# A change to a kernel

A Trainium2 kernel in raw Bass for eight cores. Each change is traced through the code before it is run; then its result is given, and at the end why.

## The inputs

From the reference program:

~~~python
D_MODEL = 1024
BATCH = 1
SEQ = 1024
DEPTH = 1
CHUNK = 64
EPS = 1e-6
SSM_HEADS = 16
SSM_HEAD_DIM = 64
SSM_WIDTH = SSM_HEADS * SSM_HEAD_DIM
SSM_GROUPS = 2
D_STATE = 128
SSM_CONV = 4
XBC_WIDTH = SSM_WIDTH + 2 * SSM_GROUPS * D_STATE
ATTN_HEADS = 16
KV_HEADS = 4
HEAD_DIM = 64
ATTN_WIDTH = ATTN_HEADS * HEAD_DIM
KV_WIDTH = KV_HEADS * HEAD_DIM
WINDOW = 128
WINDOW_CHUNKS = WINDOW // CHUNK
ROPE_DIMS = HEAD_DIM // 4
ROPE_THETA = 500000.0
MIX_WIDTH = SSM_WIDTH + ATTN_WIDTH
IN_WIDTH = SSM_WIDTH + XBC_WIDTH + SSM_HEADS + ATTN_WIDTH + 2 * KV_WIDTH
D_FF = 2816
FFN_CONV = 3
kernel_name = 'hymba_ssd_swa_sink_convglu_block'
_drawn_inputs = setup_inputs
def setup_inputs(seed: int = 0) -> dict:
    key = jax.random.key(seed)
    ks = jax.random.split(key, 20)
    f32 = jnp.float32
    x = jax.random.normal(ks[0], (BATCH, SEQ, D_MODEL), f32)
    offset = jax.random.randint(ks[1], (BATCH, 1), 0, 1024) * CHUNK
    positions = (offset + jnp.arange(SEQ)[None, :]).astype(jnp.int32)
    norm_mix = 1.0 + 0.02 * jax.random.normal(ks[2], (DEPTH, D_MODEL), f32)
    w_in = jax.random.normal(ks[3], (DEPTH, D_MODEL, IN_WIDTH), f32) * D_MODEL ** -0.5
    conv_w = jax.random.normal(ks[4], (DEPTH, SSM_CONV, XBC_WIDTH), f32) * SSM_CONV ** -0.5
    conv_b = 0.02 * jax.random.normal(ks[5], (DEPTH, XBC_WIDTH), f32)
    dt0 = jnp.exp(jax.random.uniform(ks[6], (DEPTH, SSM_HEADS), f32, np.log(1e-3), np.log(1e-1)))
    dt_bias = dt0 + jnp.log(-jnp.expm1(-dt0))
    a_log = jnp.log(jax.random.uniform(ks[7], (DEPTH, SSM_HEADS), f32, 1.0, 16.0))
    d_skip = 1.0 + 0.1 * jax.random.normal(ks[8], (DEPTH, SSM_HEADS), f32)
    ssm_norm = 1.0 + 0.02 * jax.random.normal(ks[9], (DEPTH, SSM_WIDTH), f32)
    q_norm = 1.0 + 0.02 * jax.random.normal(ks[10], (DEPTH, HEAD_DIM), f32)
    k_norm = 1.0 + 0.02 * jax.random.normal(ks[11], (DEPTH, HEAD_DIM), f32)
    sinks = 0.5 * jax.random.normal(ks[12], (DEPTH, ATTN_HEADS), f32)
    w_out = jax.random.normal(ks[13], (DEPTH, MIX_WIDTH, D_MODEL), f32) * MIX_WIDTH ** -0.5
    norm_ffn = 1.0 + 0.02 * jax.random.normal(ks[14], (DEPTH, D_MODEL), f32)
    w_ffn_in = jax.random.normal(ks[15], (DEPTH, D_MODEL, 2 * D_FF), f32) * D_MODEL ** -0.5
    ffn_conv_w = jax.random.normal(ks[16], (DEPTH, FFN_CONV, D_FF), f32) * FFN_CONV ** -0.5
    ffn_conv_b = 0.02 * jax.random.normal(ks[17], (DEPTH, D_FF), f32)
    w_ffn_out = jax.random.normal(ks[18], (DEPTH, D_FF, D_MODEL), f32) * D_FF ** -0.5
    return {'x': x, 'positions': positions, 'norm_mix': norm_mix, 'w_in': w_in,
            'conv_w': conv_w, 'conv_b': conv_b, 'dt_bias': dt_bias, 'a_log': a_log,
            'd_skip': d_skip, 'ssm_norm': ssm_norm, 'q_norm': q_norm, 'k_norm': k_norm,
            'sinks': sinks, 'w_out': w_out, 'norm_ffn': norm_ffn, 'w_ffn_in': w_ffn_in,
            'ffn_conv_w': ffn_conv_w, 'ffn_conv_b': ffn_conv_b, 'w_ffn_out': w_ffn_out}
def setup_inputs(seed=0):
    import zlib
    import numpy as np
    out = dict(_drawn_inputs(seed))
    spreads = {}
    factors = {'norm_mix': 2.829,
     'conv_b': 2.997,
     'ssm_norm': 4.523,
     'q_norm': 8.0,
     'k_norm': 8.0,
     'sinks': 8.0,
     'norm_ffn': 4.507,
     'ffn_conv_b': 6.382,
     'd_skip': 40.526}
    for name, (base, spread) in spreads.items():
        noise = np.random.default_rng([zlib.crc32(name.encode()), seed]).standard_normal(out[name].shape)
        drawn = base * np.exp(spread * noise) if base else spread * noise
        out[name] = __import__('jax').numpy.asarray(drawn.astype(out[name].dtype))
    for name, factor in factors.items():
        out[name] = (out[name] * factor).astype(out[name].dtype)
    return out
~~~

## The kernel

This version passes the check below. Parts that the changes do not touch are left out, as marked.

~~~python
import itertools
from contextlib import ExitStack
import numpy as np
import concourse.bass as bass
from concourse import mybir
F32 = mybir.dt.float32
F32R = mybir.dt.float32r
I32 = mybir.dt.int32
ACT = mybir.ActivationFunctionType
ALU = mybir.AluOpType
AX = mybir.AxisListType
NCORES = 8
P = 128
L = 1024
# ... lines 15 to 19 left out
SSM_H, SSM_P, SSM_G, STATE, SSM_CONV = 16, 64, 2, 128, 4
SSM_W = SSM_H * SSM_P
Q_H, KV_H, HD, CHUNK = 16, 4, 64, 64
GRP = Q_H // KV_H
ROPE = HD // 4
# ... lines 25 to 29 left out
KV0 = Q0 + Q_H * HD
D_FF = 2816
NF = D_FF // P
FFN_CONV = 3
BIG = 1e30
OWN = L // NCORES
HALO = FFN_CONV - 1
NE = OWN + HALO
E0 = L - NE
KEY0 = L - 2 * P
NKEY = L - KEY0
QPAD = 8
NQ, QC0 = OWN + QPAD, L - OWN - QPAD
CC0 = E0 - 4
NC_ = L - CC0
NCH = 256
NCHUNK = L // NCH
PRE_T = KEY0 // P
NBX = 2 * SSM_G + NK
EARLY_SLOTS = 8
SLOTS = 18
LOW_ROW = 32
SPREAD = LOW_ROW + SSM_H
GROUP = 4
NG = -(-NF // GROUP)
WIDTH = [min(GROUP, NF - g * GROUP) * P for g in range(NG)]
VALUES = [(g, i) for g in range(NG) for i in range(WIDTH[g] // P)]
# ... lines 57 to 62 stand in the diff
        FFN_ORDER.append(("gate", _f))
    if _f == DOWN_LAG + 1:
        FFN_ORDER.append(("down", 0))
    if _f + GROUP < NF:
        FFN_ORDER.append(("value", _f + GROUP))
    if _f > DOWN_LAG:
# ... lines 69 to 75 stand in the diff
UNITS = WINDOWS + BLOCKS + LATE_WINDOWS + [("attn", m) for m in range(NK)] + [("ssm", m) for m in range(NK)] + FFN_ORDER
UNIT = {name: n for n, name in enumerate(UNITS)}
NU = len(UNITS)
U_OUT = UNIT["attn", 0]
SPLIT = [UNIT[name] for name in BLOCKS] + [UNIT[name] for name in FFN_ORDER if name[0] != "gate"]
SPLIT_NO = {UNITS[u]: n for n, u in enumerate(SPLIT)}
NBUF = 3
def buf(n):
    return n % 2 if n < NB else (n - NB) % NBUF
NB = len(BLOCKS)
VEC, _n = {}, 0
for _name, _w in (("g_mix", NK), ("g_ffn", NK), ("g_ssm", NK), ("conv_w", NBX * SSM_CONV), ("conv_b", NBX), ("ffn_w", NF * FFN_CONV),
                  ("ffn_b", NF), ("gq", 1), ("gq_pair", 1), ("gk", 1), ("gk_pair", 1), ("dskip", NK), ("valid", NT), ("inv_freq", 1),
                  ("sink", 8), ("sink_halo", 1), ("dt_bias", SSM_H), ("a_log", SSM_H), ("key_mask", CHUNK)):
    VEC[_name] = slice(_n, _n + _w)
    _n += _w
NVEC = _n
CST, _n = {}, 0
for _name, _w in (("ident", P), ("ones", P), ("upto", P), ("after", P), ("half", 2), ("cap6", NE), ("cap7", NE), ("fold", SSM_H)):
    CST[_name] = slice(_n, _n + _w)
    _n += _w
NCST = _n
# ... lines 98 to 106 left out
    def link(self, ins, meanwhile=lambda: None):
# ... lines 108 to 111 left out
def over(ap, n):
    return ap.unsqueeze(1).to_broadcast([ap.shape[0], n, ap.shape[1]])
def each(ap, n):
    return ap.unsqueeze(2).to_broadcast([ap.shape[0], ap.shape[1], n])
def share(nc, ctx, *groups):
    size = lambda group: sum(-(-int(np.prod(shape[1:])) // 8) * 8 for _, shape, _ in group)
# ... lines 118 to 127 left out
def build():
# ... lines 129 to 133 left out
    pos_d = dram_in("pos", [P, NKEY], I32)
# ... lines 135 to 140 left out
    sb = lambda name, shape, dt=F32: ctx.enter_context(nc.sbuf_tensor(name, shape, dt))
    sem = lambda name: ctx.enter_context(nc.semaphore(name))
# ... lines 143 to 149 left out
    own = share(nc, ctx, [("qT", [P, 8 * NQ], F32), ("kT", [P, 2, NKEY], F32), ("vt", [P, 3, KV_H * HD], F32)],
                [("rs_e0", [P, NE], F32), ("rs_e1", [P, NE], F32), ("x_ext_sb", [P, NK, NE], F32)])
    qT, kT, vt, xn = (own[n] for n in ("qT", "kT", "vt", "x_ext_sb"))
# ... lines 153 to 169 left out
    ones_r, key_mask = sb("ones_r", [P, P], F32R), sb("key_mask", [P, CHUNK], F32R)
    scan_size = 2 * NT * P + 2 * 4 * NE + 2 * 2 * NE
    late = share(nc, ctx, [("x_sb", [P, NCHUNK, NK, NCH], F32)],
                 [("qraw", [P, 8 * NQ], F32), ("turns", [P, 2, NKEY], F32), ("ksq", [P, 2, NKEY], F32),
                  ("k_wide", [P, 8, HD], F32), ("cconv", [P, 2, NE], F32), ("rest_of_scan", [P, scan_size // 4], F32),
                  ("rest", [P, 2, NKEY], F32), ("kswap", [P, 2, NKEY], F32), ("qsq", [P, 8 * NQ], F32),
                  ("qswap", [P, 8 * NQ], F32)],
# ... lines 177 to 179 left out
    x_sb, aT, probT, turns, ksq, k_wide, cconv, rest, qraw, kswap, qsq, qswap = (
        late[n] for n in ("x_sb", "aT", "probT", "turns", "ksq", "k_wide", "cconv", "rest", "qraw", "kswap", "qsq", "qswap"))
    xall, W, Ce, prob = ([late[f"{n}{i}"] for i in range(2)] for n in ("xall", "W", "Ce", "prob"))
    three = share(nc, ctx,
# ... lines 184 to 189 left out
                  + [(f"vsb{n}", [P, GROUP * P], F32) for n in range(2)])
# ... lines 191 to 196 left out
    kraw, vraw = (before_b[:, n * 2 * NKEY:(n + 1) * 2 * NKEY].rearrange("p (m t) -> p m t", m=2) for n in range(2))
    posi, dtT = S[:, 0:NKEY].bitcast(I32), conv[1]
    wave, ang = (S[:, NKEY:3 * NKEY].rearrange("p (w t) -> p w t", w=2), S[:, 3 * NKEY:])
    spins = cb[:, :, :, :].rearrange("p g t n -> p (g t n)")[:, 0:2 * NKEY].rearrange("p (w t) -> p w t", w=2)
    craw = before_b[:, 4 * NKEY:4 * NKEY + 2 * NC_].rearrange("p (m t) -> p m t", m=2)
    x_sq = [sq.rearrange("p (k t) -> p k t", k=NK) for sq in (flat3(zy)[:, 0:NK * NCH], three["conv"][:, :, :].rearrange("p a b -> p (a b)"))]
    k_wave, q_wave = turns, rest[:, :, 0:NQ]
# ... lines 204 to 214 left out
    psum = lambda name, banks: ctx.enter_context(nc.psum_tensor(name, [P, banks, 512], F32))
    pa, pt, pu = psum("ps_proj", 4), psum("ps_turn", 2), psum("ps_attn", 2)
    ident, ones, upto, after, half, fold = (cst[:, CST[n]] for n in ("ident", "ones", "upto", "after", "half", "fold"))
# ... lines 218 to 223 left out
    chunk_cols = lambda i: slice(chunk(i) * NCH, (chunk(i) + 1) * NCH)
    h_chunk = lambda i, part, ks: hT[:, ks, part, chunk_cols(i)]
    h_full = x_sb[:, chunk(0)]
    k_half = [slice(0, NK // 2), slice(NK // 2, NK)]
# ... lines 228 to 231 left out
    marks = flat(pa[:, 2:, :]).rearrange("p (n c) -> p n c", c=P)
    heads_out = pa[:, 2, :]
    v_tiles = flat(pu[:, :, :]).rearrange("p (n c) -> p n c", c=P)
    k_sums_ps = pu[:, 1, NCH:NCH + 8]
    q_sums_ps = pu[:, 0, 8 * QPAD:8 * QPAD + 17]
    pair_bank = lambda p: pa[:, p % 4 if p < NPAIR else (p - NPAIR) % 2, :]
    decay_ps = pu[:, 1, 0:2 * NE]
    stat_cols = [slice(16, 17), slice(0, 8), slice(8, 16)]
    sink_of = [vec[:, VEC["sink_halo"]], vec[:, VEC["sink"]], vec[:, VEC["sink"]]]
    nsink_of = [nsink[:, 8:9], nsink[:, 0:8], nsink[:, 0:8]]
    part_q = [QPAD, CHUNK, CHUNK]
    part_at = [0, 8 * QPAD, 8 * QPAD + 8 * CHUNK]
    part_cols = lambda a: slice(part_at[a], part_at[a] + 8 * part_q[a])
    by_block = lambda ap, a: ap.rearrange("p (b q) -> p b q", q=part_q[a])
    part_wave = lambda a, w: over(q_wave[:, w, a and QPAD + (a - 1) * CHUNK:QPAD + a * CHUNK], 8)
    prob_of = [prob[1][:, 0:1, :], prob[0][:, :, :], prob[1][:, :, :]]
    marks_of = [marks[:, 0:1, :], marks, marks]
# ... lines 249 to 266 left out
    rest_sums, ones_set, later_done = sem("rest_sums"), sem("ones_set"), sem("later_done")
# ... lines 268 to 294 left out
    with ctx, nc.Block() as block:
        @block.sync
        def _(sp):
# ... lines 298 to 310 left out
            def swap_halves(dst, src, landed):
                for head in (0, HD):
                    for to, at in ((head, head + RH), (head + RH, head)):
                        sp.dma_start(dst[to:to + RH], src[at:at + RH]).then_inc(landed, 16)
# ... lines 315 to 328 left out
            for u in range(EARLY_SLOTS, NU):
# ... lines 330 to 333 left out
                if u == UNIT["z", 0]:
# ... lines 335 to 338 left out
                    swap_halves(qswap, qraw, q_swapped)
                unit(u)
            for n in range(2):
                cols = slice(n * 512, (n + 1) * 512)
# ... lines 343 to 346 left out
        def _(act):
            def split_hi(n):
                wait_raw(act, SPLIT[n])
                if PRIOR[n] is not None:
                    act.wait_ge(split_used, PRIOR[n] + 1)
                nc.scalar.activation(w_hi[buf(n)][:, :], raw[slot(SPLIT[n])][:, :], ACT.Copy).then_inc(w_hi_done, 1)
            def square_x(i):
                if i >= 2:
                    act.wait_ge(x_summed, i - 1)
                for h in range(2):
                    act.wait_ge(x_in[i + 1 if i else h], 16)
                    src = x_sb[:, chunk(i), k_half[h]] if i else first_half(h)
                    nc.scalar.activation(x_sq[i % 2][:, k_half[h]], src, ACT.Square).then_inc(x_squared, 1)
# ... lines 360 to 375 left out
            def gained(dst, src, gain, k, sem_):
                nc.scalar.activation(dst[:, k, :], src[:, k, :], ACT.Copy, scale=one(gain, k)).then_inc(sem_, 1)
# ... lines 378 to 380 left out
            def exps(a):
                cs = stat_cols[a]
                act.wait_ge(ntop_done, a + 1)
                for n in range(cs.stop - cs.start):
                    c = slice(cs.start + n, cs.start + n + 1)
                    nc.scalar.activation(prob_of[a][:, n, :], marks_of[a][:, n, :], ACT.Exp, bias=ntop[:, c], scale=q_rs[:, c], accum_out=row_sum[:, c])
                nc.scalar.activation(sink_exp[:, cs], sink_arg[:, cs], ACT.Exp).then_inc(exp_done, 1)
            def copy_probT(a):
                act.wait_ge(prob_turned, a + 1)
                n = 1 if a == 0 else 8
                nc.scalar.activation(probT[:, 0:n, :], marks[:, 0:n, :], ACT.Copy).then_inc(probT_done, 1)
# ... lines 392 to 418 left out
            def conv_gate(f):
# ... lines 420 to 422 left out
                nc.scalar.activation(cv[f % 2][:, :], gate_sb[f % 2][:, HALO:], ACT.Identity, bias=one("ffn_b", f),
# ... lines 424 to 427 left out
            def hidden_high(f):
                act.wait_ge(hidf_done, f + 1)
                if f >= DOWN_LAG:
                    act.wait_ge(split_used, SPLIT_NO["down", f - DOWN_LAG] + 1)
                nc.scalar.activation(hid[f % DOWN_LAG][:, 0], hidf[f % 2][:, :], ACT.Copy).then_inc(hid_hi, 1)
            def h2_high(m):
                nc.scalar.activation(h2s[:, m, 0, :], xn[:, m, HALO:], ACT.Copy, scale=one("g_ffn", m)).then_inc(h2_hi, 1)
            def copy_value(g):
                act.wait_ge(split_used, SPLIT_NO["value", max(v for v in range(NF) if VALUES[v][0] == g)] + 1)
                if g >= 2:
                    act.wait_ge(value_turned, g - 1)
                nc.scalar.activation(vsb[g % 2][:, 0:WIDTH[g]], pa[:, 2 + g % 2, 0:WIDTH[g]], ACT.Copy).then_inc(value_copied, 1)
# ... lines 440 to 457 left out
            split_hi(0)
            x_root(3)
            split_hi(1)
# ... lines 461 to 463 left out
            for b in range(2 + NK):
# ... lines 465 to 473 left out
                if b == 1:
                    act.wait_ge(v_turned, 1)
                    nc.scalar.activation(vt[:, :, :], flat(pu[:, :, :])[:, 0:3 * KV_H * HD].rearrange("p (r c) -> p r c", r=3), ACT.Copy).then_inc(v_done, 1)
                    act.wait_ge(c_conv, 1)
                    nc.scalar.activation(CT[:, :, :], cconv[:, :, :], ACT.Silu).then_inc(c_silu, 1)
                if b == 3:
                    wait_used(act, UNIT["q", 7])
                    nc.scalar.activation(qsq[:, :], qraw[:, :], ACT.Square).then_inc(q_sq, 1)
                if b in (5, 7, 9):
                    copy_probT((b - 5) // 2)
                if b == 2:
                    act.wait_ge(rest_sums, 1)
                    nc.scalar.activation(t4[:, 0:PRE_T, :], pa[:, 2, 0:PRE_T * SSM_H].rearrange("p (t h) -> p t h", h=SSM_H), ACT.Exp).then_inc(r_exp, 1)
# ... lines 487 to 489 left out
                if b + 2 < NB:
                    split_hi(b + 2)
# ... lines 492 to 503 left out
            nc.scalar.activation(zr, zr, ACT.Silu).then_inc(z_silu, 1)
            copy_state(7)
            for n, ks in enumerate((range(NK - 1), range(NK - 1, NK))):
                act.wait_ge(gated, n + 1)
                for k in ks:
                    gained(mixS, yv, "g_ssm", k, mixS_done)
                nc.scalar.activation(zr[:, ks.start:ks.stop, :], yv[:, ks.start:ks.stop, :], ACT.Square).then_inc(y_sq, 1)
            split_hi(NB)
            token_root(0)
            for m in range(NK):
                act.wait_ge(xn_done, m + 1)
                gained(h2, xn, "g_ffn", m, h2_done)
                nc.scalar.activation(zr[:, m, :], xn[:, m, :], ACT.Square).then_inc(xn_sq, 1)
                h2_high(m)
                if m in (1, 3):
                    split_hi(NB + (m + 1) // 2)
            token_root(1)
            copy_xnT(0)
            copy_xnT(1)
            split_hi(NB + 3)
            conv_gate(0)
            split_hi(NB + 4)
            copy_value(0)
# ... lines 527 to 535 stand in the diff
                if f == 2:
                    act.wait_ge(rs_turned, 1)
                    nc.scalar.activation(token_rs[:, :], rs_ps[:, 0:1], ACT.Copy).then_inc(token_rs_done, 1)
                silu_gate(f)
                if 3 <= f < TAIL:
                    split_hi(SPLIT_NO["down", f - 3])
                if f == TAIL:
                    split_hi(SPLIT_NO["down", AHEAD[f] + 1])
                if f == NF - 1:
                    split_hi(SPLIT_NO["down", f])
                hidden_high(f)
                if f == TAIL:
                    split_hi(SPLIT_NO["down", AHEAD[f] + 2])
                    copy_value(NG - 1)
        @block.gpsimd
        def _(pool):
            c = Chain(pool, pool_step)
            def inverse_root(dst, src, n):
                c.link(nc.gpsimd.tensor_tensor(dst, src, power[:, 0:n], ALU.pow))
            def add_squares(ks):
                for k in ks:
                    c.link(nc.gpsimd.tensor_tensor(zr[:, 0, :], zr[:, 0, :], zr[:, k, :], ALU.add))
            def spread_acs(j):
                if j >= 2:
                    pool.wait_ge(decay_mm, j - 1)
                nc.gpsimd.tensor_tensor(acsD[j % 2][0:SPREAD, :, :], over(acsT[0:SPREAD, :].bitcast(F32), 2), each(fold[0:SPREAD, 2 * j:2 * j + 2], NE), ALU.mult).then_inc(spread_done, 1)
            def scan_step(j):
                g = j // (NK // SSM_G)
                pool.wait_ge(c_exp, j + 1)
                nc.gpsimd.tensor_tensor(Ce[j % 2][:, :, :], Ce[j % 2][:, :, :], over(CT[:, g, :], 2), ALU.mult).then_inc(Ce_done, 1)
                if j + 2 < NK:
                    spread_acs(j + 2)
            def skip(j):
# ... lines 569 to 571 left out
                nc.gpsimd.tensor_scalar(xd[j % 2][:, :], conv[j % 2][:, E0:], one("dskip", j), None, ALU.mult).then_inc(xd_done, 1)
# ... lines 573 to 576 left out
            for b in range(2 + NK):
# ... lines 578 to 583 left out
                if b == 0:
# ... lines 585 to 589 left out
                    for dst, at, gain in ((k_wave, 0, "gk"), (q_wave, NKEY - NQ, "gq")):
# ... lines 591 to 594 left out
                    nc.gpsimd.tensor_copy(k_wide[:, :, :], each(k_rs[:, :], HD)).then_inc(k_widened, 1)
# ... lines 596 to 617 left out
        def _(dve):
            c = Chain(dve, vector_step)
            def split_lo(n):
                dve.wait_ge(w_hi_done, n + 1)
                nc.vector.tensor_tensor(w_lo[buf(n)][:, :], raw[slot(SPLIT[n])][:, :], w_hi[buf(n)][:, :].bitcast(F32), ALU.subtract).then_inc(w_lo_done, 1)
# ... lines 623 to 628 left out
                sq = x_sq[i % 2]
                dve.wait_ge(x_squared, 2 * i + 2)
                c.link(nc.vector.tensor_tensor(sq[:, 0:4], sq[:, 0:4], sq[:, 4:], ALU.add))
                c.link(nc.vector.tensor_tensor(sq[:, 0:2], sq[:, 0:2], sq[:, 2:4], ALU.add))
                nc.vector.tensor_tensor(sq[:, 0], sq[:, 0], sq[:, 1], ALU.add).then_inc(x_halved, 1)
            def h_low(i):
                for h in range(2):
                    dve.wait_ge(h_hi, 2 * i + h + 1)
                    if i:
                        for k in range(4 * h, 4 * h + 4):
                            ins = nc.vector.scalar_tensor_tensor(h_chunk(i, 1, k), x_sb[:, chunk(i), k], one("g_mix", k), h_chunk(i, 0, k).bitcast(F32), ALU.mult, ALU.subtract)
                    else:
                        ins = nc.vector.tensor_tensor(h_chunk(i, 1, k_half[h]), x_sb[:, chunk(i), k_half[h]], h_chunk(i, 0, k_half[h]).bitcast(F32), ALU.subtract)
                    ins.then_inc(h_lo, 1)
            def invert_rms(i):
                dve.wait_ge(rms_done, i + 1)
                nc.vector.reciprocal(rs_x[:, chunk_cols(i)], rs_x[:, chunk_cols(i)]).then_inc(rs_done, 1)
            def take(p):
                kind, m = PAIRS[p]
                c0, cols = COLUMNS[kind]
                ps, norm = two(pair_bank(p)[:, 0:2 * cols], cols), rs_x[:, c0:c0 + cols]
                wait_used(dve, UNIT[kind, m + 1])
# ... lines 651 to 661 stand in the diff
                nc.vector.tensor_tensor(dst, src, norm, ALU.mult).then_inc(taken, 1)
            def wave_angles():
                dve.wait_ge(pos_in, 16)
                c.link(nc.vector.tensor_scalar(ang[:, :], posi[:, :], one("inv_freq"), None, ALU.mult))
                for w, quarter in enumerate((0.0, 0.25)):
                    ins = nc.vector.tensor_scalar(spins[:, w], ang[:, :], float(1 / (2 * np.pi)), quarter, ALU.mult, ALU.add)
                c.link(ins)
                nearest = 1.5 * 2.0 ** 23
                c.link(nc.vector.tensor_scalar(spins[:, :, :], spins[:, :, :], nearest, None, ALU.add))
                c.link(nc.vector.tensor_scalar(spins[:, :, :], spins[:, :, :], nearest, None, ALU.subtract))
                left, src = 2 * np.pi, over(ang[:, :], 2)
                for n in range(4):
                    m, e = np.frexp(left)
                    piece = float(np.ldexp(np.floor(m * 256) / 256, e)) if n < 3 else float(np.float32(left))
                    left -= piece
                    c.link(nc.vector.scalar_tensor_tensor(wave[:, :, :], spins[:, :, :], -piece, src, ALU.mult, ALU.add))
                    src = wave[:, :, :]
                c.link(nc.vector.tensor_scalar(wave[:, 1], wave[:, 1], float(np.pi / 2), None, ALU.add))
                nc.vector.tensor_scalar(wave[:, :, :], wave[:, :, :], 3.1415925, -3.1415925, ALU.min, ALU.max).then_inc(angles, 1)
            def cosines():
                dve.wait_ge(waves_made, 2)
                nc.vector.tensor_tensor(kT[:, :, :], kraw[:, :, :], over(k_wave[:, 1, :], 2), ALU.mult).then_inc(k_cos, 1)
                dve.wait_ge(taken, NPAIR)
                for a in range(3):
                    nc.vector.tensor_tensor(by_block(qT[:, part_cols(a)], a), by_block(qraw[:, part_cols(a)], a), part_wave(a, 1), ALU.mult).then_inc(q_cos, 1)
            def k_finish():
                dve.wait_ge(k_swapped, 64)
                dve.wait_ge(k_cos, 1)
                c.link(nc.vector.tensor_tensor(kswap[:, :, :], kswap[:, :, :], over(k_wave[:, 0, :], 2), ALU.mult))
                c.link(nc.vector.tensor_tensor(kT[:, :, :], kT[:, :, :], kswap[:, :, :], ALU.add))
                dve.wait_ge(k_rs_turned, 1)
                nc.vector.tensor_tensor(kT[:, :, :], kT[:, :, :], two(pu[:, 0, :], NKEY), ALU.mult).then_inc(k_done, 1)
            def q_finish(a):
                q, other = qT[:, part_cols(a)], qswap[:, part_cols(a)]
                dve.wait_ge(q_swapped, 64)
                dve.wait_ge(q_cos, a + 1)
                c.link(nc.vector.tensor_tensor(by_block(other, a), by_block(other, a), part_wave(a, 0), ALU.mult))
# ... lines 699 to 724 left out
            def heads(a):
                dve.wait_ge(pv_mm, a + 1)
                if a == 0:
                    src, dst = heads_out[:, 0:8 * QPAD].rearrange("p (b q) -> p b q", q=QPAD)[:, :, QPAD - HALO:], aT[:, :, 0:HALO]
                else:
                    src, dst = heads_out.rearrange("p (b q) -> p b q", q=CHUNK), aT[:, :, HALO + (a - 1) * CHUNK:HALO + a * CHUNK]
                nc.vector.tensor_copy(dst, src).then_inc(aT_done, 1)
            def decays_begin():
                dts = pt[:, 0, 0:NT * SSM_H].rearrange("p (t h) -> p t h", h=SSM_H)
                dve.wait_ge(dt_turned, 1)
                c.link(nc.vector.tensor_tensor(t1[:, :, :], dts, over(vec[:, VEC["dt_bias"]], NT), ALU.add))
# ... lines 736 to 739 left out
            def decays_end():
# ... lines 741 to 750 left out
                nc.vector.scalar_tensor_tensor(dA[:, :, :], dt[:, :, :], -1.0, over(ea[:, :], NT), ALU.mult, ALU.mult).then_inc(dA_ready, 1)
            def decay_sums():
# ... lines 753 to 755 left out
                nc.vector.tensor_scalar(nacs[:, :, :], pa[:, 2, at:at + 2 * SSM_H].rearrange("p (t h) -> p t h", h=SSM_H), -1.0, None, ALU.mult)
                at += 2 * SSM_H + 2 * P - NE
                acs = pa[0:SSM_H, 2, at:at + NE]
# ... lines 759 to 762 left out
            def take_half(b, n):
# ... lines 764 to 769 left out
                cols = slice(n * 512, (n + 1) * 512)
                nc.vector.tensor_tensor(pre[:, SSM_CONV - 1 + cols.start:SSM_CONV - 1 + cols.stop], pa[:, n, :], rs_x[:, cols], ALU.mult).then_inc(pre_done, 1)
# ... lines 772 to 784 left out
            def read_x(j):
# ... lines 786 to 791 left out
                weights = wx[:, :, 2 * j:2 * j + 2].unsqueeze(3).to_broadcast([P, NT, 2, SSM_P])
# ... lines 793 to 805 left out
            def mix_weights(j):
# ... lines 807 to 809 left out
                nc.vector.tensor_tensor(W[j % 2][:, :, :, :], W[j % 2][:, :, :, :], cb[:, g].unsqueeze(2).to_broadcast([P, 2, 2, NE]), ALU.mult).then_inc(W_done, 1)
# ... lines 811 to 818 left out
            def gate_y(ks):
                nc.vector.tensor_tensor(yv[:, ks.start:ks.stop, :], yv[:, ks.start:ks.stop, :], zr[:, ks.start:ks.stop, :], ALU.mult).then_inc(gated, 1)
            def attn_add(m):
# ... lines 822 to 825 left out
                nc.vector.tensor_tensor(xn[:, m, :], pa[:, m % 4, 0:NE], xe[:, m, :], ALU.add).then_inc(attn_added, 1)
            def ssm_add(m):
                wait_used(dve, UNIT["ssm", m])
                c.link(nc.vector.tensor_tensor(ssm_part[m % 2][:, :], pa[:, m % 4, 0:NE], rs_e[0][:, :], ALU.mult))
                nc.vector.tensor_tensor(xn[:, m, :], ssm_part[m % 2][:, :], xn[:, m, :], ALU.add).then_inc(xn_done, 1)
            def read_gate(f):
# ... lines 832 to 834 left out
                nc.vector.tensor_tensor(gate_sb[f % 2][:, :], pa[:, f % 2, 0:NE], rs_e[1][:, :], ALU.mult).then_inc(gate_read, 1)
# ... lines 836 to 843 left out
            def hidden(f):
                g, i = f // GROUP, f % GROUP
# ... lines 846 to 848 left out
            def h2_low(m):
                dve.wait_ge(h2_hi, m + 1)
                nc.vector.tensor_tensor(h2s[:, m, 1, :], h2[:, m, HALO:], h2s[:, m, 0, :].bitcast(F32), ALU.subtract).then_inc(h2_lo, 1)
            def hidden_low(f):
                dve.wait_ge(hid_hi, f + 1)
                nc.vector.tensor_tensor(hid[f % DOWN_LAG][:, 1], hidf[f % 2][:, :], hid[f % DOWN_LAG][:, 0].bitcast(F32), ALU.subtract).then_inc(hid_lo, 1)
            nc.vector.memset(eps[:, :], EPS).then_inc(eps_set, 1)
            c.link(nc.vector.memset(power_one[:, :], 1.0))
            nc.vector.tensor_copy(ones_r[:, :], power_one[:, :].to_broadcast([P, P])).then_inc(ones_set, 1)
            scale_x()
            halve_x(0)
            h_low(0)
            dve.wait_ge(vec_in, 16)
            wave_angles()
            halve_x(1)
            dve.wait_ge(wdt_in, 16)
            nc.vector.tensor_tensor(wdt_gained[:, :, :], wdt[:, :, :], each(vec[:, VEC["g_mix"]], 32), ALU.mult).then_inc(wdt_scaled, 1)
            h_low(1)
            invert_rms(0)
            take(0)
            halve_x(2)
            take(1)
            take(2)
            h_low(2)
            first_chunk_dead(dve)
            take(3)
            take(4)
            invert_rms(1)
            halve_x(3)
            take(5)
            h_low(3)
            split_lo(0)
            take(6)
            invert_rms(2)
            split_lo(1)
            x_dead(dve)
            nc.vector.tensor_copy(key_mask[:, :], vec[:, VEC["key_mask"]])
            nc.vector.tensor_scalar(nsink[:, :], vec[:, VEC["sink"].start:VEC["sink_halo"].stop], -1.0, None, ALU.mult)
            nc.vector.memset(pre[:, 0:SSM_CONV - 1], 0.0)
            invert_rms(3)
            for p in range(7, NPAIR):
                take(p)
            dve.wait_ge(rs_done, NCHUNK)
            dve.wait_ge(dt_mm, NCHUNK)
            nc.vector.tensor_tensor(dtT, flat(pt[:, :, :]), rs_x[:, :], ALU.mult).then_inc(dt_copied, 1)
            for b in range(2 + NK):
                if b == 3:
                    decay_sums()
                take_half(b, 0)
                if b == 1:
# ... lines 899 to 904 left out
                if b == 0:
                    dve.wait_ge(k_ss, 1)
                    nc.vector.tensor_scalar(k_ms[:, :], k_sums_ps, 1.0 / HD, EPS, ALU.mult, ALU.add).then_inc(k_ms_done, 1)
# ... lines 908 to 911 left out
                if b == 3:
                    dve.wait_ge(q_ss, 1)
                    nc.vector.tensor_scalar(q_ms[:, :], q_sums_ps, HD * EPS, None, ALU.add).then_inc(q_ms_done, 1)
# ... lines 915 to 937 left out
                if b + 2 < NB:
                    split_lo(b + 2)
# ... lines 940 to 954 left out
            attn_add(2)
            y_add(7)
            dve.wait_ge(y_done, 8)
            gate_y(range(NK - 1, NK))
            for m in range(3, NK):
                attn_add(m)
            split_lo(NB)
            invert_token_rms(0)
            for m in range(NK):
                ssm_add(m)
                if m:
                    h2_low(m - 1)
                if m in (2, 4):
                    split_lo(NB + m // 2)
            h2_low(NK - 1)
            invert_token_rms(1)
            read_gate(0)
            split_lo(NB + 3)
            convolve_gate(0)
            split_lo(NB + 4)
            for f in range(NF):
                if f:
# ... lines 977 to 985 stand in the diff
                    split_lo(SPLIT_NO["down", f - 3])
                if f == TAIL:
                    split_lo(SPLIT_NO["down", AHEAD[f] + 1])
                    split_lo(SPLIT_NO["down", AHEAD[f] + 2])
                if f == NF - 1:
                    split_lo(SPLIT_NO["down", f])
            hidden_low(NF - 1)
            dve.wait_ge(token_rs_done, 1)
            dve.wait_ge(xnT_done, 2)
            for n, (made, done) in enumerate(((left_made, o_left), (split_used, o_right))):
                cols = slice(n * 512, (n + 1) * 512)
                dve.wait_ge(made, len(SPLIT) if n else 1)
                nc.vector.scalar_tensor_tensor(o[:, cols], pu[:, n, :], token_rs[:, :], xnT[:, cols], ALU.mult, ALU.add).then_inc(done, 1)
        @block.tensor
        def _(pe):
            mm, turn = nc.tensor.matmul, nc.tensor.transpose
            def project(u, ps, tokens, ready=None):
                s = slot(u)
                wait_raw(pe, u)
                for k in range(NK):
                    if ready is not None:
                        pe.wait_ge(ready, k + 1)
                    ins = mm(ps, raw[s][:, k * P:(k + 1) * P], tokens(k), start=k == 0, stop=k == NK - 1)
                ins.then_inc(used, 1)
            def windows(p):
                c0, n = COLUMNS[WINDOWS[2 * p][0]]
                if p >= 4:
                    pe.wait_ge(taken, p - 3)
                for u in (2 * p, 2 * p + 1):
                    project(u, pair_bank(p)[:, u % 2 * n:(u % 2 + 1) * n], lambda k: h_full[:, k, c0 - KEY0:c0 - KEY0 + n], None if u else x_scaled)
# ... lines 1016 to 1025 left out
            def sum_x(i):
# ... lines 1027 to 1029 left out
                if not i:
                    pe.wait_ge(ones_set, 1)
                mm(x_sums[i], ones_r[:, :].bitcast(F32), x_sq[i % 2][:, 0], start=True, stop=True).then_inc(x_summed, 1)
            def turn_v():
# ... lines 1034 to 1036 left out
                for r in range(3):
                    for m in range(2):
                        ins = turn(v_tiles[:, 2 * r + m, :], vraw[:, m, r * CHUNK:r * CHUNK + P], ident)
                ins.then_inc(v_turned, 1)
            def k_sums():
# ... lines 1042 to 1044 left out
                for t in range(2):
                    for m in range(2):
                        at = t * 4 + m * 2
                        ins = mm(k_sums_ps[:, at:at + 2], ksq[:, m, t * P:(t + 1) * P], half, start=True, stop=True)
                ins.then_inc(k_ss, 1)
            def turn_k_rs():
                pe.wait_ge(k_widened, 1)
                pe.wait_ge(v_done, 1)
                for t in range(2):
                    for m in range(2):
                        at = t * 4 + m * 2
                        ins = turn(pu[:, 0, m * NKEY + t * P:m * NKEY + (t + 1) * P], flat(k_wide[:, at:at + 2, :]), ident)
                ins.then_inc(k_rs_turned, 1)
            def q_sums():
                pe.wait_ge(q_sq, 1)
                pe.wait_ge(k_done, 1)
                for a in (1, 2):
                    for b in range(4):
                        at = stat_cols[a].start + b
                        mm(q_sums_ps[:, at:at + 5:4], qsq[:, part_at[a] + b * P:part_at[a] + (b + 1) * P], half, start=True, stop=True)
                for m in range(2):
                    for s in range(2):
                        j = 2 * m + s
                        ins = mm(q_sums_ps[32 * j:32 * j + 32, 16:17], qsq[:, 32 * m:32 * m + 32], half[:, s:s + 1], start=True, stop=True)
                ins.then_inc(q_ss, 1)
            def scores(a):
                if a == 0:
                    pe.wait_ge(q_done, 3)
# ... lines 1073 to 1090 stand in the diff
                pe.wait_ge(prob_done, a + 1)
                for n in range(1 if a == 0 else 8):
                    ins = turn(marks[:, n, :], prob_of[a][:, n, :], ident)
                ins.then_inc(prob_turned, 1)
            def values(a):
                pe.wait_ge(probT_done, a + 1)
                for m, i in itertools.product(range(2), range(2 if a else 1)):
                    for s in range(2):
                        rows, j = slice(s * HD, (s + 1) * HD), 2 * m + s
                        v, at = vt[:, a, j * HD:(j + 1) * HD], (4 * m + 2 * i) * CHUNK
                        if a == 0:
                            ins = mm(heads_out[rows, 32 * m:32 * m + 32], v, probT[:, 0, 32 * j:32 * j + 32], start=True, stop=True)
                        else:
                            ins = mm(heads_out[rows, at:at + P], v, probT[:, 4 * s + 2 * m + i, :], start=True, stop=True)
                ins.then_inc(pv_mm, 1)
            def dt_chunk(i):
                if i:
                    pe.wait_ge(wdt_scaled, 1)
                    pe.wait_ge(x_in[i + 1], 16)
                else:
                    pe.wait_ge(x_scaled, NK)
                    pe.wait_ge(wdt_in, 16)
                c = chunk(i)
                for k in range(NK):
                    rows = slice(k % 4 * 32, (k % 4 + 1) * 32)
                    ins = mm(pt[rows, c // 2, c % 2 * NCH:(c % 2 + 1) * NCH], (wdt_gained if i else wdt)[:, k, :], x_sb[:, c, k, :], start=k < 4, stop=k >= 4)
                ins.then_inc(dt_mm, 1)
            def turn_dt():
                pe.wait_ge(dt_copied, 1)
                for t in range(NT):
                    ins = mm(pt[:, 0, t * SSM_H:(t + 1) * SSM_H], dtT[:, t * P:(t + 1) * P], fold, start=True, stop=True)
                ins.then_inc(dt_turned, 1)
            def sum_decays(part):
                cols = lambda t0, t1: dA[:, t0:t1, :].rearrange("p t h -> p (t h)")
                ps, n = pa[:, 2, :], PRE_T * SSM_H
                if not part:
                    pe.wait_ge(dA_ready, 1)
                    pe.wait_ge(taken, NPAIR)
                    mm(ps[:, 0:n], after, cols(0, PRE_T), start=True, stop=False)
                    pe.wait_ge(later_done, 1)
                    mm(ps[:, 0:n - SSM_H], ones, later[:, :, :].rearrange("p t h -> p (t h)"), start=False, stop=True).then_inc(rest_sums, 1)
                    return
                pe.wait_ge(r_exp, 1)
                mm(ps[:, n:n + 2 * SSM_H], upto, cols(PRE_T, NT), start=True, stop=False)
                n += SSM_H
                mm(ps[:, n:n + SSM_H], ones, cols(PRE_T, PRE_T + 1), start=False, stop=True)
                n += SSM_H
                mm(ps[0:SSM_H, n:n + P], cols(PRE_T, PRE_T + 1), upto, start=True, stop=True)
                mm(ps[0:SSM_H, n + P:n + 2 * P], cols(PRE_T + 1, NT), upto, start=True, stop=False)
                mm(ps[0:SSM_H, n + P:n + 2 * P], cols(PRE_T, PRE_T + 1), ones, start=False, stop=True).then_inc(sums, 1)
            def block_half(b, n):
# ... lines 1142 to 1149 left out
                for wt, part_ in PASSES:
                    if wt == "lo" and n == 0:
                        pe.wait_ge(w_lo_done, b + 1)
                    for k in range(NK):
                        ins = mm(pa[:, n, :], weights[wt][:, k * P:(k + 1) * P], hT[:, k, part_, n * 512:(n + 1) * 512],
# ... lines 1155 to 1165 left out
            def b_times_c(g):
                pe.wait_ge(tile_read, g + 1)
                pe.wait_ge(c_silu, 1)
                for t in range(2):
                    ins = mm(pt[:, 0, t * NE:(t + 1) * NE], conv[g % 2][:, KEY0 + t * P:KEY0 + (t + 1) * P], CT[:, g, :], start=True, stop=True)
                ins.then_inc(cb_mm, 1)
            def state(j):
                g = j // (NK // SSM_G)
                pe.wait_ge(tile_read, j + 3)
                for t in range(PRE_T):
                    ins = mm(pt[:, 0, 0:STATE], bt[:, t, g, :], xall[j % 2][:, t, :], start=t == 0, stop=t == PRE_T - 1)
                ins.then_inc(st_mm, 1)
            def repeat_decays(j):
# ... lines 1179 to 1182 left out
                else:
                    pe.wait_ge(k_done, 1)
                    pe.wait_ge(ones_set, 1)
                mm(decay_ps, ones_r[:, :], flat(acsD[j % 2][:, :, :]), start=True, stop=True).then_inc(decay_mm, 1)
            def scan_out(j):
# ... lines 1188 to 1194 left out
                halves = [(pu[h * SSM_P:(h + 1) * SSM_P, 0, 0:NE], slice(h * SSM_P, (h + 1) * SSM_P), h) for h in range(2)]
                for t in range(2):
                    for ps, rows, h in halves:
                        mm(ps, xall[j % 2][:, PRE_T + t, rows], W[j % 2][:, t, h], start=t == 0, stop=False)
                for ps, rows, h in halves:
                    ins = mm(ps, S[:, j * P + h * SSM_P:j * P + (h + 1) * SSM_P], Ce[j % 2][:, h], start=False, stop=True)
                ins.then_inc(y_mm, 1)
            def sum_tokens(n):
                pe.wait_ge(e_added, n + 1)
                mm(e_sums, ones, zr[:, 0, :], start=True, stop=True).then_inc(e_summed, 1)
            def attn_out(m):
# ... lines 1206 to 1210 left out
                project(U_OUT + m, pa[:, m % 4, 0:NE], lambda k: aT[:, k, :])
            def ssm_out(m):
# ... lines 1213 to 1216 left out
                project(UNIT["ssm", m], pa[:, m % 4, 0:NE], lambda k: mixS[:, k, :], None if m else mixS_done)
            def turn_token_rs():
                pe.wait_ge(e_rs_done, 2)
                turn(rs_ps, rs_e[1][:, HALO:], ident).then_inc(rs_turned, 1)
            def turn_xn(m):
                pe.wait_ge(xn_done, m + 1)
                turn(pu[:, m // 4, (m % 4) * P:(m % 4 + 1) * P], xn[:, m, HALO:], ident).then_inc(xn_turned, 1)
            def gate(f):
# ... lines 1225 to 1228 left out
                project(UNIT["gate", f], pa[:, f % 2, 0:NE], lambda k: h2[:, k, :], None if f else h2_done)
            def value(v):
                g, i = VALUES[v]
                n, width = SPLIT_NO["value", v], WIDTH[g]
# ... lines 1233 to 1238 left out
                for wt, part_ in PASSES:
# ... lines 1240 to 1242 left out
                    for j in range(per):
# ... lines 1244 to 1246 left out
                        ins = mm(pa[:, 2 + g % 2, 0:width], h2s[:, k, part_, :], w[:, j * width:(j + 1) * width],
                                 start=i == 0 and wt == "hi" and part_ == 0 and j == 0, stop=k == NK - 1 and wt == "lo")
                ins.then_inc(split_used, 1)
            def turn_value(g):
                pe.wait_ge(value_copied, g + 1)
                if g == 0:
                    pe.wait_ge(e_rms, 2)
                elif g == 1:
                    pe.wait_ge(token_rs_done, 1)
                else:
                    pe.wait_ge(hidf_done, GROUP * (g - 1))
                for i in range(WIDTH[g] // P):
                    ins = turn(pt[:, g % 2, i * P:(i + 1) * P], vsb[g % 2][:, i * P:(i + 1) * P], ident)
                ins.then_inc(value_turned, 1)
            def down(f):
                n_, last = SPLIT_NO["down", f], f == NF - 1
                pe.wait_ge(w_hi_done, n_ + 1)
                pe.wait_ge(hid_hi, f + 1)
                if f == 0:
                    pe.wait_ge(xnT_done, 2)
                passes = [(n, o_) for n in range(3) for o_ in range(2)]
                for n, o_ in passes[:2] + sorted(passes[2:], key=lambda pass_: pass_[1]) if last else passes:
                    if o_ == 0 and n == 1:
                        pe.wait_ge(w_lo_done, n_ + 1)
                    if o_ == 0 and n == 2:
                        pe.wait_ge(hid_lo, f + 1)
                    tok, w = ((0, w_hi), (0, w_lo), (1, w_hi))[n]
                    ins = mm(pu[:, o_, :], hid[f % DOWN_LAG][:, tok], w[buf(n_)][:, o_ * 512:(o_ + 1) * 512], start=f == 0 and n == 0, stop=last and n == 2)
# ... lines 1275 to 1283 stand in the diff
            windows(2)
            sum_x(1)
            dt_chunk(0)
            dt_chunk(1)
            dt_chunk(2)
            windows(3)
            sum_x(2)
            windows(4)
            windows(5)
            windows(6)
            dt_chunk(3)
            sum_x(3)
            for b in range(2 + NK):
                block_half(b, 0)
                if b == 0:
                    k_sums()
                if b == 1:
                    turn_v()
                if b == 2:
                    turn_k_rs()
                if b in (2, 3):
                    b_times_c(b - 2)
                if b == 2:
# ... lines 1307 to 1350 left out
            for v in range(GROUP + 1):
                value(v)
            for f in range(NF):
# ... lines 1354 to 1359 left out
                if f and f + GROUP < NF:
                    value(f + GROUP)
                if f == 1:
                    turn_value(0)
                if f and f % GROUP == 0:
                    turn_value(f // GROUP)
                if f > DOWN_LAG:
                    down(f - DOWN_LAG)
            for f in range(NF - DOWN_LAG, NF):
                down(f)
    return nc
def constants():
# ... lines 1372 to 1377 left out
    cst[r, CST["half"].start + r // HD] = 1.0
    cst[r[r % 32 < SSM_H], CST["fold"].start + r[r % 32 < SSM_H] % 32] = 1.0
    for t, name in enumerate(("cap6", "cap7")):
        cst[:, CST[name]] = np.where(KEY0 + t * P + r[:, None] <= E0 + np.arange(NE)[None, :], BIG, -BIG)
    return cst
def kernel(x, positions, norm_mix, w_in, conv_w, conv_b, dt_bias, a_log, d_skip, ssm_norm, q_norm, k_norm, sinks, w_out,
# ... lines 1384 to 1389 left out
    head_cols = np.concatenate([np.arange(h * HD, (h + 1) * HD) for two in q_heads for h in two])
    first_col = {"k": KV0, "v": KV0 + KV_H * HD, "C": XBC0 + SSM_W + SSM_G * STATE, "B": XBC0 + SSM_W, "x": XBC0, "z": 0}
# ... lines 1392 to 1394 left out
    for kind, n in UNITS:
        cols = slice(n * P, (n + 1) * P)
# ... lines 1397 to 1408 left out
        else:
            g, i = VALUES[n]
            per = D // WIDTH[g]
            tile = w_ffn_in[i * per * P:(i + 1) * per * P, D_FF + g * GROUP * P:D_FF + g * GROUP * P + WIDTH[g]]
# ... lines 1413 to 1424 left out
    vec[:, VEC["ffn_w"]] = arr(ffn_conv_w)[0].reshape(FFN_CONV, NF, P).transpose(2, 1, 0).reshape(P, NF * FFN_CONV)
    vec[:, VEC["ffn_b"]] = by_part(ffn_conv_b)
    d = np.arange(P) % HD
# ... lines 1428 to 1434 left out
    for c in range(2):
        for m in range(2):
            for i in range(2):
                vec[:, VEC["sink"].start + 4 * c + 2 * m + i] = s[GRP * (2 * m + c) + 2 * i + r // CHUNK]
    vec[:, VEC["sink_halo"].start] = s[GRP * (r // 32) + r % 32 // QPAD]
# ... lines 1440 to 1444 left out
    for core in range(NCORES):
# ... lines 1446 to 1452 left out
        in_maps.append({
            "x": x_chunks[:-1], "x_last": np.concatenate([own, np.broadcast_to(vec[:, VEC["g_mix"]], (2, P, NK))], axis=2),
            "x_ext": np.ascontiguousarray(xw[E0:].T.reshape(NK, P, NE).transpose(1, 0, 2)),
            "pos": np.ascontiguousarray(np.broadcast_to(pos_padded[core * OWN + KEY0:core * OWN + L], (P, NKEY))),
# ... lines 1457 to 1459 left out
~~~

## The check

Each version is built for the chip and then run in the instruction-level simulator with its race detector on. The run must end, and the outputs must be finite and agree with the reference within bounds. A version can fail by a data race, a semaphore race, a deadlock, NaN or inf, wrong values, a read of memory that it has not written, or a refusal by the build. The simulator fills memory that was never written with NaN and refuses most reads of bytes that still belong to an earlier tile.

## Change 1, to the kernel above

~~~diff
--- before.py
+++ after.py
@@ -57,6 +57,8 @@
 DOWN_LAG = 4
 TAIL = NF - 1 - GROUP
 AHEAD = dict(zip(range(TAIL, NF), (NF - 8, NF - 5, NF - 4, NF - 3, NF - 2)))
+AFTER_GATE = [(f + 1 + GROUP,) * (f < TAIL) for f in range(NF)]
+AFTER_GATE[0:2] = [(GROUP + 1, GROUP + 2), ()]
 FFN_ORDER = [("gate", 0)] + [("value", i) for i in range(GROUP + 1)]
 for _f in range(1, NF + DOWN_LAG):
     if _f < NF:
@@ -69,7 +71,7 @@
         FFN_ORDER.append(("down", _f - DOWN_LAG))
 WINDOWS = [("k", 0), ("k", 1), ("v", 0), ("v", 1), ("C", 0), ("C", 1)] + [("q", n) for n in range(8)]
 LATE_WINDOWS = [("z", n) for n in range(8)]
-COLUMNS = {"k": (KEY0, NKEY), "v": (KEY0, NKEY), "C": (CC0, NC_), "q": (QC0, NQ), "z": (E0, NE)}
+COLUMNS = {"k": (KEY0, NKEY), "v": (KEY0, NKEY), "C": (CC0, NC_), "q": (E0, NE), "z": (E0, NE)}
 NPAIR = len(WINDOWS) // 2
 PAIRS = (WINDOWS + LATE_WINDOWS)[::2]
 BLOCKS = [("B", g) for g in range(SSM_G)] + [("x", j) for j in range(NK)]
@@ -527,9 +529,9 @@
             for f in range(NF):
                 if f:
                     conv_gate(f)
-                if f < TAIL:
-                    split_hi(SPLIT_NO["value", f + 1 + GROUP])
-                else:
+                for v in AFTER_GATE[f]:
+                    split_hi(SPLIT_NO["value", v])
+                if f >= TAIL:
                     split_hi(SPLIT_NO["down", AHEAD[f]])
                 if (f + 1) % GROUP == 0 and f + 1 < TAIL:
                     copy_value((f + 1) // GROUP)
@@ -651,11 +653,11 @@
                 if p == 0:
                     dve.wait_ge(rs_done, 1)
                 if kind == "q":
-                    halo = by_block(qraw[:, part_cols(0)], 0)[:, m:m + 2, :]
-                    nc.vector.tensor_tensor(halo, ps[:, :, 0:QPAD], over(norm[:, 0:QPAD], 2), ALU.mult)
+                    halo = by_block(qraw[:, part_cols(0)], 0)[:, m:m + 2, QPAD - HALO:]
+                    nc.vector.tensor_tensor(halo, ps[:, :, 0:HALO], over(norm[:, 0:HALO], 2), ALU.mult)
                     dst = qraw[:, part_at[1]:].rearrange("p (a m c) -> p m a c", a=2, m=8)[:, m:m + 2]
-                    norm = norm[:, QPAD:].rearrange("p (a c) -> p a c", c=CHUNK).unsqueeze(1).to_broadcast([P, 2, 2, CHUNK])
-                    src = ps[:, :, QPAD:].rearrange("p m (a c) -> p m a c", c=CHUNK)
+                    norm = norm[:, HALO:].rearrange("p (a c) -> p a c", c=CHUNK).unsqueeze(1).to_broadcast([P, 2, 2, CHUNK])
+                    src = ps[:, :, HALO:].rearrange("p m (a c) -> p m a c", c=CHUNK)
                 else:
                     dst = {"k": kraw, "v": vraw, "C": craw, "z": zr}[kind][:, m:m + 2, :]
                     src, norm = ps, over(norm, 2)
@@ -977,9 +979,9 @@
                     read_gate(f)
                     hidden_low(f - 1)
                     convolve_gate(f)
-                if f < TAIL:
-                    split_lo(SPLIT_NO["value", f + 1 + GROUP])
-                else:
+                for v in AFTER_GATE[f]:
+                    split_lo(SPLIT_NO["value", v])
+                if f >= TAIL:
                     split_lo(SPLIT_NO["down", AHEAD[f]])
                 hidden(f)
                 if 3 <= f < TAIL:
@@ -1073,18 +1075,21 @@
                     pe.wait_ge(acs_done, 1)
                 else:
                     pe.wait_ge(aT_done, a)
-                for s in range(2):
-                    rows = slice(s * HD, (s + 1) * HD)
-                    for m in range(2):
-                        if a == 0:
+                halves = [(s, slice(s * HD, (s + 1) * HD)) for s in range(2)]
+                if a == 0:
+                    for s, rows in halves:
+                        for m in range(2):
                             j = 2 * m + s
                             ins = mm(marks[32 * j:32 * j + 32, 0, :], qT[rows, 32 * m:32 * m + 32], kT[rows, m, 0:P], start=True, stop=True)
-                            continue
+                else:
+                    for m in range(2):
                         for i in range(2):
-                            n = 4 * s + 2 * m + i
-                            qs, ks = part_at[a] + (2 * m + i) * P, a * CHUNK
-                            ins = mm(marks[:, n, :], qT[rows, qs:qs + P], kT[rows, m, ks:ks + P], start=a == 2 or n % 4 == 0, stop=a == 2)
-                    if a == 1:
+                            for s, rows in halves:
+                                n = 4 * s + 2 * m + i
+                                qs, ks = part_at[a] + (2 * m + i) * P, a * CHUNK
+                                ins = mm(marks[:, n, :], qT[rows, qs:qs + P], kT[rows, m, ks:ks + P], start=a == 2 or n % 4 == 0, stop=a == 2)
+                if a == 1:
+                    for s in range(2):
                         ins = mm(marks[:, 4 * s:4 * s + 4, 0:CHUNK], ones_r[:, :], over(key_mask[:, :], 4), start=False, stop=True)
                 ins.then_inc(s_mm, 1)
             def turn_probs(a):
@@ -1275,9 +1280,6 @@
                     if last and n == 2 and o_ == 0:
                         ins.then_inc(left_made, 1)
                 ins.then_inc(split_used, 1)
-            pe.wait_ge(ones_set, 1)
-            for _ in range(19):
-                mm(pa[:, 3, :], ones_r[:, :], over(ones_r[:, :], 4), start=True, stop=True)
             windows(0)
             sum_x(0)
             windows(1)
~~~

### Trace

1. The hunks in order.
 - Constants: `AFTER_GATE`, a list over f of the values to split.
 - `COLUMNS["q"]`: from (888, 136) to (894, 130).
 - ACT loop: `split_hi` driven by `AFTER_GATE`. Touches `w_hi`, `raw`, `w_hi_done`, `split_used`.
 - `take`, q branch: the halo writes columns 6:8 of each 8-wide block of `qraw` part 0; the rest is read from PSUM offset 2.
 - DVE loop: `split_lo` driven by `AFTER_GATE`. Touches `w_lo`, `w_lo_done`.
 - `scores`: for a of 1 and 2 the order becomes m, i, s, and the key-mask matmuls follow all scores. PSUM banks 2 and 3 of `pa`.
 - PE start: the wait on `ones_set` and 19 matmuls into `pa[:, 3, :]` are removed.

2. `AFTER_GATE` by hand. NF=22, GROUP=4, TAIL=17. The comprehension gives (5,), (6,), (7,), ..., (21,) at f=16, then () from 17 on. The slice assignment puts (5, 6) and () at f=0 and 1, keeping length 22. Values 5 to 21 each appear once. NB=10, so value v has split number 10+v up to v=8; down 0 is 19 and value 9 is 20. ACT issues 15, 16 at f=0, nothing at f=1, 17 at f=2, then 18 and 19 at f=3. The numeric order is unchanged, so `w_hi_done >= n+1` still names split n. DVE follows the same list.

3. Can `split_hi(16)` at f=0 overwrite a live buffer or block? `buf(16)` = 6 % 3 = 0, whose last tenant is split 13, value 3. The definition of `PRIOR` is left out; the wait is `act.wait_ge(split_used, PRIOR[n] + 1)`, which is 14 for tenant 13. `copy_value(0)`, issued on ACT before the loop, already waits `split_used` at `SPLIT_NO["value", 3] + 1` = 14. So this wait adds nothing. `split_lo(16)` writes `w_lo[0]` after `w_hi_done >= 17`, which follows the same use count, and `value` increments `split_used` only after its lo pass. Closed.

4. Does the raw tile of value 6 arrive without a cycle? With gate 0 at unit G, value 6 is unit G+9. With 18 slots its predecessor is G-9, attn 7, whose use precedes the ssm projections. No FFN result is needed for that load. PE runs values 0 to 4 before its loop, and value 5 at f=1 needs split 15 only. `hidden(0)` on DVE now follows `split_lo(16)`, which waits only on ACT's split 16, issued before `silu_gate(0)`. ACT waits on nothing there that DVE issues later. No cycle.

5. The q window shapes. `windows` gives c0-KEY0 = 894-768 = 126 and n = 130, so `h_full[:, k, 126:256]` is in range. The pair fills bank columns 0:260, below 512. In `take`, ps is [P, 2, 130], `ps[:, :, 0:HALO]` is tokens 894 and 895, and the destination columns 6:8 stood for 888+6 and 888+7, the same tokens. `ps[:, :, 2:]` has 128 columns, which split as 2 by 64. The norm is `rs_x[:, 894:1024]`, sliced the same way; the halo is computed before `norm` is rebound. Each instruction takes one PSUM input. Shapes and values agree.

6. Columns 0 to 5 of each halo block in `qraw` are no longer written. Who reads them, and what do they hold? Readers are the Square into `qsq`, `cosines`, the `swap_halves` DMAs, and through `qT` the a=0 scores. `qraw` heads the second group of the `late` share, over `x_sb`: 8*136*4 = 4352 bytes, within the first 8192-byte chunk of `x_sb`. The body of `share` is left out, but the listed order puts `qraw` at the start. That chunk held x, loaded by DMA and read by `square_x`, `h_low` and `dt_chunk`. The bytes are finite, not the NaN fill. The summed group is 27944 bytes against 32768 for `x_sb`, so even another placement within this group lies over x data.

7. Is that read ordered or refused? ACT waits `x_in` itself in `square_x`; DVE gets to q pairs after `h_low` and `first_chunk_dead`; the DMA has to follow `taken`. The x loads precede them all. This is one raw allocation viewed under several names, not slots of a pool. The printed code already depends on such reads: `swap_halves` writes only RH=8 rows twice per head, while `q_finish` multiplies `qswap[:, part_cols(a)]` over all partitions. A memset of `qswap` could sit in omitted lines, so this supports rather than proves.

8. Can the stale columns reach a result or make inf? In scores(0) each query is its own PSUM row, 32j plus 8 per block. `q_sums` takes a row's own square sum, and `q_ms` adds HD*EPS, so a zero column on the padded core still has a finite root. The stale q is normalised by its own sum, so its logits have the bound of a real q. `exps` subtracts the row's own top. The transposes and `values(0)` keep queries in separate columns, and `heads(0)` reads `[:, :, QPAD - HALO:]`. Only the two written tokens are kept. Finite, discarded.

9. Score order for a=1. n = 4s+2m+i runs 0, 4, 1, 5, 2, 6, 3, 7. `marks` holds n 0 to 3 in bank 2 and 4 to 7 in bank 3. Start is set for n=0 and n=4, still the first write in each bank. The Trainium skill's PSUM page says `first_mm` clears the whole bank's bits and later matmuls overwrite where they are clear; n=1, 2, 3 and 5, 6, 7 do so on disjoint columns. The mask matmuls come after and add to columns 0:64 of each n. For a=2 every matmul starts, and none accumulates, so repeated clearing is harmless.

10. Do the alternating row tiles collide? s=0 contracts rows 0 to 63, s=1 rows 64 to 127. The PSUM page warns about two row tiles writing one bank × quadrant. Here s=0 always writes bank 2 and s=1 always bank 3, so neighbours never share a bank. The mask matmuls use all rows and cannot overlap either tile. Bank 3 is now reached one matmul after bank 2: its q pairs were taken before `taken >= NPAIR` in `sum_decays(0)`, and for a=2 `aT_done` follows the previous values pass, which follows `probT_done`. `then_inc(s_mm)` is on the last matmul, and the tensor page states that matmuls end in program order. a=0 keeps its order.

11. The removed warm-up. `ones_r` is next read in `sum_x(0)`, behind its own `pe.wait_ge(ones_set, 1)`, before any score. `windows(0)` waits for raw and `x_scaled`. Bank 3 is first written by `windows(3)` with `start=k == 0`, and `take(3)` reads exactly columns 0:260. No printed reader consumes the constant the warm-up left, or its written-bits.

12. Weighing: the riskiest new access is the read of unwritten `qraw` pad columns. It closes on the x bytes beneath and on `[:, :, QPAD - HALO:]` in `heads`. Next is score alternation, closed by the fixed pairing of s with a bank. The split advance is closed by `copy_value(0)`'s wait. The forecast is a pass, with leftover doubt on `share` and the unseen lines.

Verdict before the run: it passes the check (chance of passing: 88 in 100).

### Result

The version read memory that it had not written, or went out of bounds.

~~~text
RuntimeError: Attempt to read data for sbuf tensor qraw (id: 62) accessed memory that's potentially conflicting with
  - x_sb (line 126, 
~~~

## Trying a fix

The message says that a read through `qraw` touched bytes which the simulator holds as `x_sb`. Line 126 belongs to `x_sb`, likely its allocation in `share`; the rest is cut, and the reader is not named. The old halo write filled 8 columns in each of 8 blocks of part 0. The change writes only `QPAD - HALO:`, 2 of 8, so 6 * 8 = 48 columns keep x data. `qsq`, `cosines` over `part_cols(0)` and `swap_halves` still read all 64. Step 6 found these columns but took finite x bytes as enough; ownership decides. A repair can write them through `qraw` after the x readers and before the counts in `taken`. One memset after `first_chunk_dead(dve)` does so and keeps the 130-column window; narrowing every reader would touch more lines.

~~~diff
--- before.py
+++ after.py
@@ -874,4 +874,5 @@
             h_low(2)
             first_chunk_dead(dve)
+            nc.vector.memset(by_block(qraw[:, part_cols(0)], 0)[:, :, 0:QPAD - HALO], 0.0)
             take(3)
             take(4)
~~~

All 64 halo columns now belong to `qraw`: columns 0:6 of each block by the memset, 6:8 by `take`. The memset is covered by the same wait as `take(3)` and precedes its `taken` increment on the same engine, as the halo write does. Zero queries give finite roots through `HD * EPS`, and `heads(0)` drops them. No bytes overlap and no count changes. Left-out readers and a second fault behind this one remain the risk. Chance of passing: 88 in 100.

The patched version passed the check.

The pass confirms that the 48 unwritten columns were the fault and that the memset cures it: the whole-range readers now meet zeros written through `qraw`. Which reader raised the message stays open; the patched version was not run on a chip. It gives up no part of the change and costs one more DVE instruction. Its place rests on `first_chunk_dead`, whose body is left out.

## Why change 1 failed

The rule comes from the check: most reads are refused where the bytes still belong to an earlier tensor, whatever finite value they hold, and a write under the new name is what passes them on. Before the change, `ps[:, :, 0:QPAD]` wrote all eight columns of each halo block, which protected every whole-range reader.

By the printed code a chip would likely be unharmed: the leftovers are finite x values, each query has its own row of `marks` and its own sum, and `heads(0)` keeps only `QPAD - HALO:`. By the same lines the memset changes no kept result; what it mends is the read of bytes that `qraw` had not written.

The trace in hindsight. Steps 6 and 7 went wrong. Step 6 found the columns, the readers and the overlay, then closed on "The bytes are finite, not the NaN fill." The check also refuses most reads of bytes that still belong to an earlier tile, so finiteness was the wrong test. Step 7 answered "This is one raw allocation viewed under several names, not slots of a pool", assuming without evidence that ownership is not tracked between names made by `share`. The check's own wording, with `qraw` and `x_sb` heading two groups of one `share` call, was reason to expect the refusal. Its `qswap` precedent rested on unseen lines: `swap_halves` fills only part of the rows while `q_finish` reads all, so the passing code likely has another write of `qswap`, and the case argued for suspicion. Step 8's point that the values are discarded bears on the chip only. Step 12 ranked this read as the riskiest access, rightly, but its forecast of a pass was wrong. The patched version adds only the missing write and passes, so the score order, the advanced splits and the removed warm-up needed no repair.

To carry over. When a change narrows a write into a tensor that shares bytes with an earlier one, compare the columns still written under the new name with every read that covers more than them. Finite leftovers and discarded results do not satisfy an ownership check.
